# A change to a kernel

A Trainium2 kernel in Tile for eight cores. Each change is traced through the code before it is run; then its result is given, and at the end why.

## The inputs

From the reference program:

~~~python
D_MODEL = 2048
BATCH = 1
SEQ = 256
DEPTH = 1
HEAD_DIM = 128
SB_HEADS = 8
NSA_HEADS = 8
NSA_KV_GROUPS = 2
NSA_HPG = NSA_HEADS // NSA_KV_GROUPS
CMP_BLOCK = 32
CMP_STRIDE = 16
SLC_BLOCK = 64
N_SELECT = 16
WINDOW = 512
Q_BLOCK = 128
SLC_Q_BLOCK = 64
D_FF = 5632
NORM_EPS = 1e-6
NEG_INF = -1e30
FORCED_SCORE = 1e9
IN_SIZES = ([SB_HEADS * HEAD_DIM] * 3 + [NSA_HEADS * HEAD_DIM]
            + [NSA_KV_GROUPS * HEAD_DIM] * 6 + [3 * NSA_HEADS, 2 * D_MODEL])
IN_COLS = sum(IN_SIZES)
kernel_name = "hybrid_stickbreaking_nsa_macaron_block"
_drawn_inputs = setup_float32
def setup_float32(seed: int = 0) -> dict:
    key = jax.random.key(0)
    ks = jax.random.split(key, 22)
    f32 = jnp.float32
    L = DEPTH
    dense = lambda k, shape, fan_in: jax.random.normal(k, shape, f32) * fan_in ** -0.5
    gain = lambda k: 1.0 + 0.02 * jax.random.normal(k, (L, D_MODEL), f32)
    return {
        "x": jax.random.normal(ks[0], (BATCH, SEQ, D_MODEL), f32),
        "ffn1_pre_g": gain(ks[1]),
        "ffn1_w_in": dense(ks[2], (L, D_MODEL, 2 * D_FF), D_MODEL),
        "ffn1_w_out": dense(ks[3], (L, D_FF, D_MODEL), D_FF),
        "ffn1_post_g": gain(ks[4]),
        "mix_pre_g": gain(ks[5]),
        "w_in": dense(ks[6], (L, D_MODEL, IN_COLS), D_MODEL),
        "cmp_pos_k": 0.02 * jax.random.normal(ks[7], (L, CMP_BLOCK, HEAD_DIM), f32),
        "cmp_k_w1": dense(ks[8], (L, CMP_BLOCK * HEAD_DIM, HEAD_DIM), CMP_BLOCK * HEAD_DIM),
        "cmp_k_w2": dense(ks[9], (L, HEAD_DIM, HEAD_DIM), HEAD_DIM),
        "cmp_pos_v": 0.02 * jax.random.normal(ks[10], (L, CMP_BLOCK, HEAD_DIM), f32),
        "cmp_v_w1": dense(ks[11], (L, CMP_BLOCK * HEAD_DIM, HEAD_DIM), CMP_BLOCK * HEAD_DIM),
        "cmp_v_w2": dense(ks[12], (L, HEAD_DIM, HEAD_DIM), HEAD_DIM),
        "w_branch_sb": dense(ks[13], (L, SB_HEADS * HEAD_DIM, D_MODEL), SB_HEADS * HEAD_DIM),
        "w_branch_nsa": dense(ks[14], (L, NSA_HEADS * HEAD_DIM, D_MODEL), NSA_HEADS * HEAD_DIM),
        "w_out": dense(ks[15], (L, D_MODEL, D_MODEL), D_MODEL),
        "mix_post_g": gain(ks[16]),
        "ffn2_pre_g": gain(ks[17]),
        "ffn2_w_in": dense(ks[18], (L, D_MODEL, 2 * D_FF), D_MODEL),
        "ffn2_w_out": dense(ks[19], (L, D_FF, D_MODEL), D_FF),
        "ffn2_post_g": gain(ks[20]),
    }
def setup_float32(seed=0):
    import zlib
    import numpy as np
    out = dict(_drawn_inputs(seed))
    spreads = {}
    factors = {'ffn1_pre_g': 3.527,
     'ffn1_post_g': 5.35,
     'mix_pre_g': 3.046,
     'cmp_pos_k': 28.971,
     'cmp_pos_v': 27.742,
     'mix_post_g': 12.349,
     'ffn2_pre_g': 19.716,
     'ffn2_post_g': 36.948}
    for name, (base, spread) in spreads.items():
        noise = np.random.default_rng([zlib.crc32(name.encode()), seed]).standard_normal(out[name].shape)
        drawn = base * np.exp(spread * noise) if base else spread * noise
        out[name] = __import__('jax').numpy.asarray(drawn.astype(out[name].dtype))
    for name, factor in factors.items():
        out[name] = (out[name] * factor).astype(out[name].dtype)
    return out
def setup_inputs():
    return {k: jnp.asarray(v).astype(jnp.bfloat16) for k, v in setup_float32(0).items()}
~~~

## The kernel

This version passes the check below. Parts that the changes do not touch are left out, as marked.

~~~python
import numpy as np
import ml_dtypes
import concourse.bass as bass
import concourse.tile as tile
from concourse import mybir
bf = mybir.dt.bfloat16
f32 = mybir.dt.float32
A = mybir.AluOpType
AF = mybir.ActivationFunctionType
AX = mybir.AxisListType.X
ET = mybir.EngineType
NB = ml_dtypes.bfloat16
ALL = ("core_a", "core_b", "hbm")
SCALE = 128.0 ** -0.5
NEG = -1e30
EPS = 1e-6
def input_shard_spec():
    c2 = (None, None, ALL)
    c1 = (None, ALL)
    r1 = (None, ALL, None)
    return {
        "ffn2_w_out": c2, "w_branch_sb": c2, "w_branch_nsa": c2, "w_out": c2,
        "ffn1_post_g": c1, "mix_pre_g": c1, "mix_post_g": c1, "ffn2_pre_g": c1, "ffn2_post_g": c1,
        "ffn1_w_out": r1, "cmp_k_w1": r1, "cmp_v_w1": r1, "cmp_pos_k": r1, "cmp_pos_v": r1,
    }
def _common_table():
    i = np.arange(128)
    negtri = -(i[:, None] > i[None, :]).astype(np.float64)
    negones = -np.ones((128, 128))
    past = (i[:, None] < i[None, :]).astype(np.float64)
    negm = np.where(past > 0, 0.0, NEG)
    return np.concatenate([negtri, negones, past, negm], axis=1).astype(NB)
def _sel_table():
    t = np.zeros((128, 4))
    for r in range(8):
        for i, w in enumerate((1.0, 1.0, 2.0, 1.0)):
            t[4 * r + i, i] = w / 2048
    return t.astype(NB)
def _head_table():
# ... lines 40 to 45 left out
        end = np.arange(15) * 16 + 31
# ... lines 47 to 52 left out
    return out.astype(NB)
def kernel(tc, ins, outs):
    nc = tc.nc
    with tc.sbuf_pool(name="sb", bufs=1) as sb, tc.psum_pool(name="ps", bufs=1) as pp:
        with tc.manual_schedule(engines={ET.PE, ET.SP, ET.Activation, ET.DVE, ET.Pool}):
            _body(tc, nc, sb, pp, ins, outs)
def _body(tc, nc, sb, pp, ins, outs):
    x_in = ins["x"][0]
    out = outs[0][0]
    V, S, P, G = nc.vector, nc.scalar, nc.tensor, nc.gpsimd
# ... lines 63 to 66 left out
    def st(shape, dt=f32, name="t", tag="", bufs=None):
        names[name] = names.get(name, 0) + 1
        return sb.tile(shape, dt, name=f"{name}_{names[name]}", tag=tag, bufs=bufs)
    def ps(tag="mm", dt=f32):
        names["ps"] = names.get("ps", 0) + 1
        n = {"mm": 4, "y": 2, "st": 2}[tag]
        return pp.tile([128, 512 if dt == f32 else 1024], dt, name=f"ps_{names['ps']}", tag="p" + tag, bufs=n)
    begun = set()
    def mm(o, l, r, start, stop):
        first = o.tensor.name not in begun
        begun.add(o.tensor.name)
        P.matmul(o, l, r, start=first, stop=stop, skip_group_check=True)
    class Stream:
        def __init__(self, items):
            self.items = items
        def fill(self, n=None):
            n = len(self.items) if n is None else n
            for it in self.items[:n]:
                it()
            self.items = self.items[n:]
# ... lines 87 to 93 left out
    def load_x(e, c, h):
        e.dma_start(out=xt[:, h, c * 1024:(c + 1) * 1024], in_=x_in[h * 128:(h + 1) * 128, c * 1024:(c + 1) * 1024])
    load_x(nc.sync, 0, 0)
    load_x(nc.sync, 0, 1)
    nc.scalar.dma_start(out=gst[0:16, :], in_=ins["ffn1_pre_g"][0].rearrange("(k p) -> k p", p=128))
    load_x(nc.scalar, 1, 0)
    load_x(nc.scalar, 1, 1)
    zeros = st([128, 512], bf, "zeros")
    def warm_up(n):
        p = ps("st")
        for _ in range(n):
            mm(p[:], zeros[:, 0:128], zeros[:], True, True)
    V.memset(zeros[:], 0.0)
    warm_up(6)
    nc.gpsimd.dma_start(out=cst[:], in_=common[:, :])
    gst2 = st([16, 128], bf, "gst2")
    row = 0
    for nm in ("ffn1_post_g", "mix_pre_g", "mix_post_g", "ffn2_pre_g"):
        nc.gpsimd.dma_start(out=gst2[row:row + 2, :], in_=ins[nm][0].rearrange("(k p) -> k p", p=128))
        row += 2
    for nm in ("cmp_pos_k", "cmp_pos_v"):
        nc.gpsimd.dma_start(out=gst2[row:row + 4, :], in_=ins[nm][0])
        row += 4
    pid = nc.sync.partition_id()
    vpid = nc.vector.partition_id()
    negtri, negones, past, negm = (cst[:, i * 128:(i + 1) * 128] for i in range(4))
    eps = st([128, 1], f32, "eps")
    V.memset(eps[:], EPS)
    one = st([128, 1], f32, "one")
    V.memset(one[:], 1.0)
    sel = st([128, 4, 128], f32, "sel")
    selrow = st([128, 4], bf, "selrow")
    nc.gpsimd.dma_start(out=selrow[:], in_=nc.inline_tensor(_sel_table(), "sel_tab")[:, :])
    ones1f = st([128, 128], f32, "ones1f")
    V.memset(ones1f[:], 1.0)
    h1 = st([128, 16, 256], bf, "h1", tag="h8")
    diag = st([128, 2, 128], f32, "diag", tag="xg", bufs=2)
    R1 = st([128, 256], f32, "R1", tag="bt", bufs=2)
    queue = []
    issued = []
    behind = []
    depth = [4]
    def load(dst, src):
        d = nc.sync.dma_start(out=dst, in_=src)
        if behind:
            tc.add_manual_dep(d.ins, behind.pop().ins.name,
                              mybir.DependencyInfo(mybir.DependencyClass.Sync, mybir.DependencyReason.DATA),
                              reason="let the exchange go first")
        n = depth[0]
        if len(issued) >= n:
            tc.add_manual_dep(d.ins, issued[-n].ins.name,
                              mybir.DependencyInfo(mybir.DependencyClass.Sync, mybir.DependencyReason.DATA),
                              reason="pace")
        issued.append(d)
        return d
    def load_wi(w_in):
        wa = st([128, 16, 2, 256], bf, "wia", tag="wia")
        v = w_in[0].rearrange("(k p) (t c) -> p k t c", p=128, t=2)
        for k, n in ((0, 2), (2, 2), (4, 4), (8, 4), (12, 4)):
            for t in range(2):
                load(wa[:, k:k + n, t, :], v[:, k:k + n, t, bass.ds(pid * 704, 256)])
        return wa
    def load_wb(w_in):
        wb = st([128, 16, 960], bf, "wib", tag="wib")
        v = w_in[0].rearrange("(k p) (t c) -> p k t c", p=128, t=2)
        for k in range(0, 16, 2):
            for t in range(2):
                load(wb[:, k:k + 2, t * 512:t * 512 + 448], v[:, k:k + 2, t, bass.ds(pid * 704 + 256, 448)])
        return wb
    def load_wo(w_out, after):
        behind.append(after)
        wo = st([128, 44, 256], bf, "wo", tag="wo")
        v = w_out[0].rearrange("(r q) c -> q r c", q=704)
        v2 = w_out[0].rearrange("(j o q) c -> q j o c", q=704, o=2)
        for m in (2, 3, 5, 4, 0, 1):
            if m < 5:
                for r in range(0, 8, 4):
                    load(wo[:, m * 8 + r:m * 8 + r + 4, :], v[m * 128:(m + 1) * 128, r:r + 4, :])
            else:
                for o in range(2):
                    load(wo[o * 64:(o + 1) * 64, 40:44, :], v2[640:704, :, o, :])
        return wo
    xo = st([128, 2, 256], bf, "xo", tag="kT")
    wa1 = load_wi(ins["ffn1_w_in"])
    nc.sync.dma_start(out=xo[:], in_=x_in.rearrange("(h p) c -> p h c", p=128)[:, :, bass.ds(pid * 256, 256)])
    htab = st([128, 336], bf, "htab")
    nc.sync.dma_start(out=htab[:], in_=heads[bass.ds(pid, 1), :, :].rearrange("o p c -> p (o c)"))
    wb1 = load_wb(ins["ffn1_w_in"])
    wo1 = st([128, 6, 2048], bf, "wo1", tag="wo")
    nc.gpsimd.memset(wo1[64:128, 5, :], 0.0)
    wov1 = ins["ffn1_w_out"][0]
    for c in range(0, 2048, 512):
        load(wo1[:, 0:3, c:c + 512], wov1[0:384, c:c + 512].rearrange("(k p) c -> p k c", p=128))
# ... lines 187 to 189 left out
    wt = st([128, 16, 216], bf, "wt")
    mw = ins["w_in"][0].rearrange("(k p) c -> p k c", p=128)
    j = pid & 3
    g = pid // 4
# ... lines 194 to 204 left out
    for i, nm in enumerate(("k", "v")):
        load(cw1[:, i], ins[f"cmp_{nm}_w1"][0].rearrange("(i d) h -> d i h", d=128))
        load(cw2[:, i], ins[f"cmp_{nm}_w2"][0])
    gpost = st([128, 256], bf, "gpost")
    nc.sync.dma_start(out=gpost[:], in_=ins["ffn2_post_g"][0].partition_broadcast(128))
    act = st([128, 2, 48, 128], bf, "act", tag="act")
    actf = act[:].rearrange("p h s f -> p (h s f)")
    part = lambda h, a, n: actf[:, h * 6144 + a * 128:h * 6144 + (a + n) * 128]
    xh1 = st([128, 2, 8, 2, 128], bf, "xh1")
    stats = [st([128, 128], f32, f"stats{i}") for i in range(4)]
# ... lines 215 to 217 left out
    p0 = ps("st", bf)
    P.transpose(p0[:, 0:16], gst[:], ident[0:16, 0:16])
    V.tensor_copy(gv[:, 0:16], p0[:, 0:16])
    g1, gp1, gn1, gp2, gn2 = gv[:, 0:16], gv[:, 16:18], gv[:, 18:20], gv[:, 20:22], gv[:, 22:24]
    sq4 = st([128, 2, 2], f32, "sq4")
    junk = st([128, 1024], bf, "junk", tag="junk")
    junkv = st([128, 1024], bf, "junkv", tag="mg")
    def x_turn(c, h):
        pt = ps("mm", bf)
        for i in range(8):
            f = c * 8 + i
            P.transpose(pt[:, i * 128:(i + 1) * 128], xt[:, h, f * 128:(f + 1) * 128], ident)
        if h == 0:
            V.tensor_tensor(h1[:, c * 8:(c + 1) * 8, 0:128], pt[:].rearrange("p (a b) -> p a b", a=8),
                            g1[:, c * 8:(c + 1) * 8].unsqueeze(2).to_broadcast([128, 8, 128]), op=A.mult)
        else:
            for i in range(8):
                f = c * 8 + i
                S.activation(h1[:, f, 128:256], pt[:, i * 128:(i + 1) * 128], AF.Copy, scale=g1[:, f:f + 1])
    def x_squares(c, h):
        v = xt[:, h, c * 1024:(c + 1) * 1024]
        if h == 0:
            V.scalar_tensor_tensor(junkv[:], v, 1.0, v, op0=A.mult, op1=A.mult, accum_out=sq4[:, c, 0:1])
        else:
            S.activation(junk[:], v, AF.Square, accum_out=sq4[:, c, 1:2])
    x_turn(0, 0)
    x_turn(0, 1)
    x_turn(1, 0)
    for t in stats:
        V.memset(t[:], 0.0)
    with tc.collective(replica_groups=[list(range(8))],
                       shared_outs=[act[:], xh1[:], *[c[:] for c in cpart], *[s[:] for s in stats], *[f[:] for f in fstat]],
                       sems=60) as cc:
        nsem = [0]
        def send(dst, src, pat="R p f -> S p R f"):
            sem = cc.sems[nsem[0]]
            nsem[0] += 1
            inc = cc.remote_dma_broadcast_einops(dst, src, remote_sem=sem, repeat=pat)
            cc.wait_inc(sem, inc, acquire=[dst])
        def scatter(dst, src):
            sem = cc.sems[nsem[0]]
            nsem[0] += 1
            inc = cc.remote_dma_broadcast_einops(dst, src, remote_sem=sem, rearrange="R p S f -> S p R f")
            cc.wait_inc(sem, inc, acquire=[dst])
        def x_rms():
            ssum = st([128, 2], f32, "ssum")
            V.tensor_tensor(ssum[:], sq4[:, 0], sq4[:, 1], op=A.add)
            rst = st([128, 2], f32, "rst")
            S.activation(rst[:], ssum[:], AF.Ln, bias=eps[:], scale=1.0 / 2048)
            S.activation(rst[:], rst[:], AF.Exp, scale=-0.5)
            S.preload_act_table_set("silu_and_others")
            for h in range(2):
                V.tensor_scalar(diag[:, h], ident, rst[:, h:h + 1], None, op0=A.mult)
        def silu_mul(pg, pu, R, o, shape, by_exp=False):
            t1 = st(shape, f32, "t1", tag="t1", bufs=3)
            V.tensor_tensor(t1[:], pg, R, op=A.mult)
            t2 = st(shape, f32, "t2", tag="t2", bufs=3)
            if by_exp:
                tcl = st(shape, f32, "tcl", tag="sba1")
                V.tensor_scalar(tcl[:], t1[:], -40.0, None, op0=A.max)
                S.activation(tcl[:], tcl[:], AF.Exp, scale=-1.0)
                S.activation(tcl[:], tcl[:], AF.Ln, bias=one[:shape[0]])
                S.activation(tcl[:], tcl[:], AF.Exp, scale=-1.0)
                V.tensor_tensor(t2[:], pu, R, op=A.mult)
                V.tensor_tensor(t1[:], t1[:], t2[:], op=A.mult)
                V.tensor_tensor(o, t1[:], tcl[:], op=A.mult)
                return
            S.activation(t1[:], t1[:], AF.Silu)
            V.tensor_tensor(t2[:], pu, R, op=A.mult)
            V.tensor_tensor(o, t1[:], t2[:], op=A.mult)
        def unit_w(wa, wb, m, k):
            if m < 2:
                return [wa[:, k, t, m * 128:(m + 1) * 128] for t in range(2)]
            if m < 5:
                return [wb[:, k, t * 512 + (m - 2) * 128:t * 512 + (m - 1) * 128] for t in range(2)]
            return [wb[:, k, 384:512]]
        def join_rest(wb, k=0, n=16):
            V.tensor_copy(wb[:, k:k + n, 448:512], wb[:, k:k + n, 896:960])
        def unit_mm(pu, wa, wb, m, rhs, T, ks):
            for k in ks:
                for t, w in enumerate(unit_w(wa, wb, m, k)):
                    mm(pu[:, t * T:(t + 1) * T], w, rhs(k), k == 0, k == 15)
        own = part(0, 32, 12).rearrange("p (m t) -> p m t", m=6)
        def silu_own(pu, m, hs=(0, 2)):
            a, b = hs[0] * 128, hs[1] * 128
            if m < 5:
                silu_mul(pu[:, a:b], pu[:, 256 + a:256 + b], R1[:, a:b], own[:, m, a:b], [128, b - a])
            else:
                silu_mul(pu[0:64, a:b], pu[64:128, a:b], R1[0:64, a:b], own[0:64, 5, a:b], [64, b - a])
        def unit_out(pu, m, R, h, by_exp=False):
            T = 128
            if m < 5:
                a = st([128, T], bf, "au", tag="au", bufs=3)
                silu_mul(pu[:, 0:T], pu[:, T:2 * T], R, a[:], [128, T], by_exp)
                dst = act[:, h, m * 8:(m + 1) * 8]
            else:
                a = st([64, T], bf, "ar", tag="ar", bufs=2)
                silu_mul(pu[0:64, 0:T], pu[64:128, 0:T], R[0:64], a[:], [64, T], by_exp)
                dst = act[0:64, h, 40:48]
            send(dst, a[:])
        def stack_rem(h):
            v = act[:, h, 40:48].rearrange("p (j o) t -> p o j t", o=2)
            V.tensor_copy(v[64:128, 0], v[0:64, 1])
        def wrow(kk):
            return kk if kk < 40 else 40 + (kk - 40) // 2
        def unit_ks(m):
            return range(m * 8, m * 8 + 8) if m < 5 else range(40, 48, 2)
        gg = st([128, 2, 128], bf, "gg")
        pcs = [st([128, 128], bf, f"pc{h}") for h in range(2)]
        rhs1 = lambda k: h1[:, k, :]
        pu = [ps("y"), ps("y")]
        for k0 in range(0, 16, 2):
            for m in range(2):
                unit_mm(pu[m], wa1, wb1, m, rhs1, 256, (k0, k0 + 1))
            if k0 == 0:
                x_squares(0, 1)
                x_turn(1, 1)
                for c in range(2):
                    x_squares(c, 0)
                x_squares(1, 1)
                x_rms()
            if k0 == 12:
                pR = ps("st")
                for h in range(2):
                    mm(pR[:, h * 128:(h + 1) * 128], ones1f[:], diag[:, h], True, True)
                S.copy(R1[:], pR[:, 0:256])
        V.memset(own[64:128, 5], 0.0)
        for m in range(2):
            silu_own(pu[m], m)
        p0 = ps("st", bf)
        P.transpose(p0[:, 0:16], gst2[:], ident[0:16, 0:16])
# ... lines 349 to 357 left out
        def bc2(ap):
            return ap.unsqueeze(1).to_broadcast([128, 2, 128])
# ... lines 360 to 364 left out
        class Bd:
# ... lines 366 to 380 left out
            def squares(self, y):
                self.y = y = y[:, 0:256].rearrange("p (c t) -> p c t", c=2)
                self.sq = st([128, 2, 128], bf, "sq", tag="sq", bufs=2)
                S.activation(self.sq[:], y, AF.Square)
                self.xy = st([128, 2, 128], bf, "xy", tag="xy", bufs=2)
                V.tensor_tensor(self.xy[:], y, self.xgp[:], op=A.mult)
            def rows(self):
                p = ps("st")
                for c in range(2):
                    mm(p[:, 0:128], wcol[:, 3], self.xsq[:, c], c == 0, False)
                for c in range(2):
                    mm(p[:, 0:128], wcol[:, c], self.sq[:, c], False, False)
                for c in range(2):
                    mm(p[:, 0:128], wcol[:, 2], self.xy[:, c], False, c == 1)
                r = st([4, 128], f32, "srow", tag="srow", bufs=2)
                V.tensor_copy(r[:], p[0:4, 0:128])
                send(self.s[0:32, :], r[:], "R p f -> S (R p) f")
                self.t = st([128, 2, 128], f32, "bt", tag="bt", bufs=2)
                self.tg = st([128, 2, 128], f32, "btg", tag="btg", bufs=2)
                for c in range(2):
                    V.tensor_scalar(self.tg[:, c], self.y[:, c], self.gp[:, c:c + 1], self.gn[:, c:c + 1], op0=A.mult, op1=A.mult)
            def keep(self):
                for c in range(2):
                    V.tensor_scalar(self.t[:, c], self.y[:, c], self.gp[:, c:c + 1], None, op0=A.mult)
            def apply(self, also=lambda: None):
                p1, p = ps("st"), ps("st")
                mm(p1[:, 0:128], sel[:, 0], self.s[:], True, True)
                r = st([128, 128], f32, "br", tag="br", bufs=2)
                S.activation(r[:], p1[:, 0:128], AF.Ln, bias=eps[:])
                S.activation(r[:], r[:], AF.Exp, scale=-0.5)
                also()
                for i in range(1, 4):
                    mm(p[:, i * 128:(i + 1) * 128], sel[:, i], self.s[:], True, True)
                V.tensor_tensor(self.tg[:], self.tg[:], bc2(r[:]), op=A.mult)
                xb = st([128, 2, 128], bf, "xb", tag="xb", bufs=2)
                V.tensor_tensor(xb[:], self.tg[:], self.xg[:], op=A.add)
                send(self.xh, xb[:].rearrange("p c t -> p (c t)"))
                self.r, self.p = r, p
            def rnext(self):
                r, p = self.r, self.p
                u = st([128, 128], f32, "bu", tag="bu", bufs=2)
                V.tensor_tensor(u[:], p[:, 128:256], r[:], op=A.mult)
                V.tensor_tensor(u[:], u[:], p[:, 256:384], op=A.add)
                V.tensor_tensor(u[:], u[:], r[:], op=A.mult)
                V.tensor_tensor(u[:], u[:], p[:, 384:512], op=A.add)
                V.tensor_scalar(u[:], u[:], 0.0, None, op0=A.max)
                self.R = st([128, 128], f32, "Rn", tag="Rn", bufs=2)
                S.activation(self.R[:], u[:], AF.Ln, bias=eps[:])
                S.activation(self.R[:], self.R[:], AF.Exp, scale=-0.5)
            def residual(self):
                G.tensor_tensor(self.t[:], self.t[:], bc2(self.r[:]), op=A.mult)
                G.tensor_tensor(self.x, self.t[:], self.xprev, op=A.add)
            def rtok(self):
                Rt = st([128, 1], f32, "Rt", tag="Rt", bufs=2)
                j = st([128, 128], f32, "rj", tag="bu", bufs=2)
                V.scalar_tensor_tensor(j[:], self.R[:], 1.0, ident, op0=A.mult, op1=A.mult, accum_out=Rt[:])
                return Rt
        x1 = st([128, 2, 256], f32, "x1", tag="xres", bufs=2)
        xhf = lambda h: xh1[:, h].rearrange("p r c t -> p r (c t)")
        bdA = Bd(0, 0, gp1, gn1, xown, x1, xhf(0))
        bdB = Bd(1, 1, gp1, gn1, xown, x1, xhf(1))
        V.memset(gg[:], 0.0)
        for t in pcs:
            V.memset(t[:], 0.0)
        pu = {m: ps("mm") for m in (5, 2, 3, 4)}
        for k0 in range(0, 8, 2):
            for m in (2, 3, 4):
                unit_mm(pu[m], wa1, wb1, m, rhs1, 256, (k0, k0 + 1))
        join_rest(wb1)
        def unit_half(m, h):
            a = h * 128
            for k in range(0 if m == 5 else 8, 16):
                for t, w in enumerate(unit_w(wa1, wb1, m, k)):
                    mm(pu[m][:, t * 256 + a:t * 256 + a + 128], w, h1[:, k, a:a + 128], False, False)
            silu_own(pu[m], m, (h, h + 1))
        for m in (2, 5, 3, 4):
            unit_half(m, 0)
        yrecv = [part(h, 0, 16).rearrange("p (r f) -> p r f", r=8) for h in range(2)]
        ysend = [part(h, 16, 16).rearrange("p (r f) -> p r f", r=8) for h in range(2)]
        def part_mm(bank, h, g, ks):
            out = []
            for k in ks:
                for c in range(4):
                    out.append(lambda k=k, c=c: mm(bank[:, c * 128:(c + 1) * 128], wo1[:, k, g * 512 + c * 128:g * 512 + (c + 1) * 128],
                                                   own[:, k, h * 128:(h + 1) * 128], False, False))
            return Stream(out)
        def part_out(bank, h, g):
            dst = ysend[h][:, 2 * g:2 * g + 2].rearrange("p s f -> p (s f)")
            (V.tensor_copy if g % 2 else S.copy)(dst, bank[:])
            if g == 3:
                scatter(yrecv[h], ysend[h])
        def part_sum(h):
            y = ps("y")
            for r in range(8):
                mm(y[:, 0:256], ident, yrecv[h][:, r], r == 0, r == 7)
            return y
# ... lines 477 to 490 left out
        yA = part_sum(0)
        bdA.squares(yA)
        unit_half(4, 1)
        S.preload_act_table_set("natural_log_exp_and_others")
        b0, b1 = ps("mm"), ps("mm")
        bdA.rows()
        m = part_mm(b0, 1, 0, ko[:5])
        m.fill()
# ... lines 499 to 503 left out
        part_out(b1, 1, 1)
        bdA.keep()
        bdA.apply()
        for g in (2, 3):
            bk = ps("mm")
            part_mm(bk, 1, g, ko).fill()
            part_out(bk, 1, g)
        bdA.rnext()
        bdA.residual()
        depth[0] = 3
        wm = st([128, 16, 2, 256], bf, "wm", tag="wo")
        for b in range(2):
# ... lines 516 to 518 left out
        for b, nm in enumerate(("w_branch_sb", "w_branch_nsa")):
            for k in range(0, 8, 4):
                load(wbr[:, b, k:k + 4], ins[nm][0].rearrange("(k p) c -> p k c", p=128)[:, k:k + 4])
        wov = st([128, 16, 256], bf, "wov", tag="h8")
        for k in range(0, 16, 4):
            load(wov[:, k:k + 4], ins["w_out"][0].rearrange("(k p) c -> p k c", p=128)[:, k:k + 4])
        wb2 = load_wb(ins["ffn2_w_in"])
        wa2 = load_wi(ins["ffn2_w_in"])
        qn = st([128, 256], bf, "qn")
        ks = st([128, 256], bf, "ks")
# ... lines 529 to 533 left out
        def xk(h, k):
            return xh1[:, h, k // 2, k % 2, :]
        def feat(pt, i, h):
            a = 128 * max(i - 1, 0)
            return Stream([lambda k=k: mm(pt[:, a:a + 128], wq[:, k, i, :], xk(h, k), k == 0, k == 15)
                           for k in range(16)])
        def sigm(dst, l):
            V.tensor_scalar(l, l, -40.0, None, op0=A.max)
            S.activation(l, l, AF.Exp, scale=-1.0)
            S.activation(l, l, AF.Ln, bias=one[:])
            S.activation(dst, l, AF.Exp, scale=-1.0)
        kva = [part(h, 0, 12).rearrange("p (r f) -> p r f", r=8) for h in range(2)]
        oall = [[part(h, 12 + 8 * b, 8).rearrange("p (r f) -> p r f", r=8) for h in range(2)] for b in range(2)]
        mga = [part(h, 28, 16).rearrange("p (r c t) -> p r c t", r=8, c=2) for h in range(2)]
        def tokmaj(h, pt):
            return Stream([lambda k=k: mm(pt[:, 128:344], xk(h, k), wt[:, k, :], k == 0, k == 15) for k in range(16)])
        def kv_out(h, pk, R, Rt):
            kvp = st([128, 192], bf, "kvp", tag="kvp", bufs=2)
            V.tensor_tensor(kvp[:, 0:128], pk[:, 0:128], R[:], op=A.mult)
            V.tensor_scalar(kvp[:, 128:192], pk[:, 256:320], Rt[:], None, op0=A.mult)
            send(kva[h], kvp[:])
            V.tensor_scalar(vsb[:, h], pk[:, 128:256], Rt[:], None, op0=A.mult)
            gl = st([128, 24], f32, "gl", tag="gl", bufs=2)
            V.tensor_scalar(gl[:], pk[:, 320:344], Rt[:], None, op0=A.mult)
            return gl
        def gate_out(h, gl):
            sigm(gl[:], gl[:])
            def end():
                V.tensor_tensor(gl[:], gl[:], htab[:, 288 + 24 * h:312 + 24 * h], op=A.mult)
                V.tensor_reduce(gall[:, h], gl[:].rearrange("p (b h) -> p b h", b=3), axis=AX, op=A.add)
            return end
        def q_out(h, pq, R):
            s = slice(h * 128, (h + 1) * 128)
            V.scalar_tensor_tensor(qs[:, s], pq[:, 256:384], SCALE, R[:], op0=A.mult, op1=A.mult)
            V.tensor_tensor(ks[:, s], pq[:, 128:256], R[:], op=A.mult)
            V.scalar_tensor_tensor(qn[:, s], pq[:, 0:128], SCALE, R[:], op0=A.mult, op1=A.mult)
        def merge_mm(h, pt):
            return Stream([lambda i=i, k=k: mm(pt[:, i * 128:(i + 1) * 128], wm[:, k, i // 2, (i % 2) * 128:(i % 2 + 1) * 128],
                                               xk(h, k), k == 0, k == 15) for i in range(4) for k in range(16)])
        def merge_out(h, pt, R):
            V.tensor_tensor(mg[:, h], pt[:].rearrange("p (i t) -> p i t", i=4),
                            R[:].unsqueeze(1).to_broadcast([128, 4, 128]), op=A.mult)
            sigm(mg[:, h], mg[:, h])
        osb = st([128, 2, 128], bf, "osb")
        ons = st([128, 2, 128], bf, "ons")
        class SB:
            def __init__(self, h):
                self.h = h
                self.blk = [(h, True)] + ([(0, False)] if h else [])
                self.n = len(self.blk) * 128
            def z(self):
                self.pz = ps("mm")
                for i, (kh, _) in enumerate(self.blk):
                    mm(self.pz[:, i * 128:(i + 1) * 128], ks[:, kh * 128:(kh + 1) * 128],
                       qs[:, self.h * 128:(self.h + 1) * 128], True, True)
                a = st([128, self.n], f32, "sba", tag=f"sba{self.h}")
                S.activation(a[:], self.pz[:, 0:self.n], AF.Abs)
                S.activation(a[:], a[:], AF.Exp, scale=-1.0)
                S.activation(a[:], a[:], AF.Ln, bias=one[:])
                self.a = a
            def logs(self):
                a = self.a
                V.scalar_tensor_tensor(a[:], self.pz[:, 0:self.n], 0.0, a[:], op0=A.max, op1=A.add)
                self.L = st([128, self.n], bf, "sbl", tag=f"sbl{self.h}")
                V.tensor_tensor(self.L[:, 0:128], a[:, 0:128], past, op=A.mult)
                if self.h:
                    V.tensor_copy(self.L[:, 128:256], a[:, 128:256])
                V.tensor_tensor(self.pz[:, 0:self.n], self.pz[:, 0:self.n], a[:], op=A.subtract)
            def suffix(self):
                for i, (_, dg) in enumerate(self.blk):
                    o = self.pz[:, i * 128:(i + 1) * 128]
                    mm(o, negtri, self.L[:, i * 128:(i + 1) * 128], False, False)
                    if dg:
                        mm(o, ident, negm, False, True)
                    else:
                        mm(o, negones, self.L[:, 0:128], False, True)
                self.w = st([128, self.n], bf, "sbw", tag=f"sbw{self.h}")
                S.activation(self.w[:], self.pz[:, 0:self.n], AF.Exp)
            def pv(self):
                p = ps("y")
                for i, (kh, _) in enumerate(self.blk):
                    mm(p[:, 0:128], vsb[:, kh], self.w[:, i * 128:(i + 1) * 128], i == 0, i == len(self.blk) - 1)
                V.tensor_copy(osb[:, self.h], p[:, 0:128])
                send(oall[0][self.h], osb[:, self.h])
        kT = st([128, 2, 256], bf, "kT", tag="kT")
        vT = st([128, 2, 4, 64], bf, "vT")
        vg = vpid // 4
        def own_kv(h):
            V.tensor_copy(kT[:, :, h * 128:(h + 1) * 128], kva[h][:, bass.ds(vg * 4 + 2, 2), 0:128])
            V.tensor_copy(vT[:, h], kva[h][:, bass.ds(vg * 4, 4), 128:192])
# ... lines 624 to 627 left out
        def gather(h):
            src = kva[h].rearrange("p (g s) f -> p g s f", g=2)
            for s in range(2):
                V.tensor_copy(full[:, s, :, h * 128:(h + 1) * 128], src[:, :, s, 0:128])
        def compress(h):
            n = 7 + h
            for s in range(2):
                for i in range(4):
                    V.tensor_scalar(blk[h][:, s, i], full[:, s, :, bass.ds(vpid * 4 + 112 * h + i, n, 16)],
                                    gv[:, 24 + s * 4 + i:25 + s * 4 + i], None, op0=A.add)
        def compress_mm(h):
            n = 7 + h
            p = ps("st")
            for s in range(2):
                for i in range(4):
                    mm(p[:, s * 2 * n:(s + 1) * 2 * n], cw1[:, s, i, :], blk[h][:, s, i].rearrange("p g c -> p (g c)"), i == 0, i == 3)
            c = st([128, 4 * n], f32, "cp", tag="cp")
            V.tensor_copy(c[:], p[:, 0:4 * n])
            send(cpart[h][:], c[:])
        def compress_act(h):
            n = 7 + h
            u = st([128, 2, n], f32, "cu", tag="cu")
            for s in range(2):
                V.tensor_reduce(u[:, s], cpart[h][:, :, bass.ds(vg * n + s * 2 * n, n)].rearrange("p r c -> p c r"), axis=AX, op=A.add)
            w = st([128, 2, n], f32, "cw", tag="cw")
            V.tensor_tensor(w[:], u[:], u[:], op=A.mult)
            V.tensor_scalar(w[:], w[:], 0.044715, 1.0, op0=A.mult, op1=A.add)
            V.tensor_tensor(w[:], w[:], u[:], op=A.mult)
            V.tensor_scalar(w[:], w[:], 1.5957691216057308, -40.0, op0=A.mult, op1=A.max)
            S.activation(w[:], w[:], AF.Exp, scale=-1.0)
            S.activation(w[:], w[:], AF.Ln, bias=one[:])
            S.activation(w[:], w[:], AF.Exp, scale=-1.0)
            return lambda: V.tensor_tensor(gg[:, :, 7 * h:7 * h + n], u[:], w[:], op=A.mult)
        def compress_w2(h):
            n = 7 + h
            p = ps("st")
            mm(p[:, 0:n], cw2[:, 0], gg[:, 0, 7 * h:7 * h + n], True, True)
            mm(p[:, 128:256], gg[:, 1, :], cw2[:, 1], True, True)
            V.tensor_copy(kcT[:, 7 * h:7 * h + n], p[:, 0:n])
            V.tensor_copy(vc[h][:], p[:, 128:256])
        class NSA:
            def __init__(self, h):
                self.h = h
                self.n = 128 * (h + 1)
                self.q = qn[:, h * 128:(h + 1) * 128]
                self.nm = st([128, 3], f32, "nm", tag=f"nm{h}")
                self.sm = st([128, 3], f32, "sm", tag=f"sm{h}")
                self.pr = st([128, 2, 256], bf, "pr", tag="pr", bufs=2)
                self.pc = pcs[h]
                self.D = st([128, 2, 128], bf, "D", tag=f"D{h}")
                self.pT = st([128, 2 * (h + 1), 128], bf, "pT", tag=f"pT{h}")
            def scores(self):
                n = self.n
                p = ps("mm")
                for b in range(2):
                    mm(p[:, b * 256:b * 256 + n], self.q, kT[:, b, 0:n], True, False)
                    mm(p[:, b * 256:b * 256 + n], ident, htab[:, 256 - n:256], False, True)
                v = p[:].rearrange("p (b k) -> p b k", b=2)[:, :, 0:n]
                V.tensor_reduce(self.nm[:, 1:3], v, axis=AX, op=A.max, negate=True)
                for b in range(2):
                    S.activation(self.pr[:, b, 0:n], v[:, b], AF.Exp, bias=self.nm[:, b + 1:b + 2], accum_out=self.sm[:, b + 1:b + 2])
            def dmat(self, bs):
                r = st([128, 3], f32, "rr", tag="rr", bufs=2)
                V.reciprocal(r[:, bs], self.sm[:, bs])
                V.tensor_tensor(r[:, bs], r[:, bs], gall[:, self.h, bs], op=A.mult)
                for b in range(bs.start, bs.stop):
                    V.tensor_scalar(self.D[:, b - 1], ident, r[:, b:b + 1], None, op0=A.mult)
            def trans(self):
                p = ps("mm")
                nb = self.h + 1
                for b in range(2):
                    for k in range(nb):
                        i = b * nb + k
                        mm(p[:, i * 128:(i + 1) * 128], self.pr[:, b, k * 128:(k + 1) * 128], self.D[:, b], True, True)
                V.tensor_copy(self.pT[:, 0:2 * nb].rearrange("p a b -> p (a b)"), p[:, 0:256 * nb])
            def pv(self):
                po = ps("y")
                nb = self.h + 1
                for b in range(2):
                    for k in range(nb):
                        mm(po[:, 0:128], vT[:, k, 2 * b:2 * b + 2, :].rearrange("p a b -> p (a b)"),
                           self.pT[:, b * nb + k], b == 0 and k == 0, False)
                mm(po[:, 0:128], vc[self.h][:], pTc[:, self.h * 128:(self.h + 1) * 128], False, True)
                V.tensor_copy(ons[:, self.h], po[:, 0:128])
                send(oall[1][self.h], ons[:, self.h])
        nmc = st([128, 2], f32, "nmc")
        smc = st([128, 2], f32, "smc")
        Dc = st([128, 2, 128], bf, "Dc")
        pTc = st([128, 256], bf, "pTc")
        def cmp_scores(h):
            n = 7 + 8 * h
            p = ps("st")
            mm(p[:, 0:n], qn[:, h * 128:(h + 1) * 128], kcT[:, 0:n], True, False)
            mm(p[:, 0:n], ident, htab[:, 256 + 16 * h:256 + 16 * h + n], False, True)
            V.tensor_reduce(nmc[:, h:h + 1], p[:, 0:n], axis=AX, op=A.max, negate=True)
            S.activation(pcs[h][:, 0:n], p[:, 0:n], AF.Exp, bias=nmc[:, h:h + 1], accum_out=smc[:, h:h + 1])
            V.reciprocal(smc[:, h:h + 1], smc[:, h:h + 1])
            V.tensor_tensor(smc[:, h:h + 1], smc[:, h:h + 1], gall[:, h, 0:1], op=A.mult)
            V.tensor_scalar(Dc[:, h], ident, smc[:, h:h + 1], None, op0=A.mult)
        def cmp_trans(h):
            p = ps("st")
            mm(p[:, 0:128], pcs[h][:], Dc[:, h], True, True)
            V.tensor_copy(pTc[:, h * 128:(h + 1) * 128], p[:, 0:128])
        pb = {}
        def branch_mm(b, h):
            p = pb[b, h] = ps("y")
            for c in range(2):
                for k in range(8):
                    mm(p[:, c * 128:(c + 1) * 128], wbr[:, b, k, c * 128:(c + 1) * 128], oall[b][h][:, k], k == 0, k == 7)
        def gated(b, h):
            V.tensor_tensor(mg[:, h, 2 * b:2 * b + 2], mg[:, h, 2 * b:2 * b + 2],
                            pb[b, h][:, 0:256].rearrange("p (i t) -> p i t", i=2), op=A.mult)
        def merged(h):
            gated(1, h)
            m = st([128, 256], bf, "mgd", tag="mgd", bufs=2)
            mv = mg[:, h].rearrange("p i t -> p (i t)")
            V.tensor_tensor(m[:], mv[:, 0:256], mv[:, 256:512], op=A.add)
            send(mga[h].rearrange("p r c t -> p r (c t)"), m[:])
        def proj(h):
            y = ps("y")
            for k in range(16):
                for c in range(2):
                    mm(y[:, c * 128:(c + 1) * 128], wov[:, k, c * 128:(c + 1) * 128], mga[h][:, k // 2, k % 2, :], k == 0, k == 15)
            return y
        sA, sB = SB(0), SB(1)
        nA, nB = NSA(0), NSA(1)
        pk, pq = ps("mm"), ps("mm")
        feat(pk, 0, 0).fill()
        tokmaj(0, pk).fill()
        RA = bdA.R
        gl = kv_out(0, pk, RA, bdA.rtok())
        gate_out(0, gl)()
        feat(pq, 1, 0).fill()
# ... lines 761 to 770 left out
        pgA = ps("mm")
# ... lines 772 to 785 left out
        bdB.rnext()
        sA.pv()
        pk, pq = ps("mm"), ps("mm")
        feat(pk, 0, 1).fill()
        tokmaj(1, pk).fill()
        gg0()
        RB = bdB.R
# ... lines 793 to 800 left out
        mA.fill(6)
        nA.pv()
        mA.fill()
        bdB.keep()
# ... lines 805 to 821 left out
        xhf2 = lambda h: xh2[:, h].rearrange("p r c t -> p r (c t)")
        bdA = Bd(0, 2, gp2, gn2, x1, x2, xhf2(0))
        sB.z()
        gg1 = compress_act(1)
        nB.scores()
        pgB = ps("mm")
        mB = merge_mm(1, pgB)
        mB.fill(12)
        gg1()
        sB.logs()
        yA = proj(0)
        compress_w2(1)
        bdA.squares(yA)
        sB.suffix()
        mB.fill(4)
        bdA.rows()
        cmp_scores(1)
        nB.dmat(slice(1, 3))
        mB.fill(10)
        cmp_trans(1)
        nB.trans()
        mB.fill(8)
        sB.pv()
        nB.pv()
        bdA.keep()
        mB.fill(12)
        bdA.apply()
        mB.fill()
        bdA.rnext()
        merge_out(1, pgB, RB)
        bdA.residual()
        branch_mm(0, 1)
        branch_mm(1, 1)
        gated(0, 1)
        merged(1)
        bdB = Bd(1, 3, gp2, gn2, x1, x2, xhf2(1))
        def xk2(h):
            return lambda k: xh2[:, h, k // 2, k % 2, :]
        def ffn2_unit(h, m, ks=range(16), pm=None):
            pm = pm or ps("mm")
            unit_mm(pm, wa2, wb2, m, xk2(h), 128, ks)
            return pm
        pm = ffn2_unit(0, 2)
        unit_out(pm, 2, bdA.R[:], 0, True)
        join_rest(wb2)
        pm = ffn2_unit(0, 3)
        unit_out(pm, 3, bdA.R[:], 0, True)
        yB = proj(1)
        bdB.squares(yB)
        pm = ffn2_unit(0, 5, range(0, 12))
        bdB.rows()
        ffn2_unit(0, 5, range(12, 16), pm)
        unit_out(pm, 5, bdA.R[:], 0, True)
        bdB.keep()
        pm = ffn2_unit(0, 4)
        bdB.apply()
        depth[0] = 4
        wo2 = load_wo(ins["ffn2_w_out"], cc.last_trigger)
        bdB.rnext()
        S.preload_act_table_set("silu_and_others")
        unit_out(pm, 4, bdA.R[:], 0)
        bdB.residual()
        for m in (0, 1):
            pm = ffn2_unit(0, m)
            unit_out(pm, m, bdA.R[:], 0)
        RB = bdB.R
        identf = st([128, 128], f32, "identf", tag="sba0")
        V.tensor_copy(identf[:], ident)
        gpf = st([128, 256], f32, "gpf", tag="btg", bufs=2)
        V.tensor_scalar(gpf[:], gpost[:], 0.5, None, op0=A.mult)
        xtok = st([128, 2, 256], f32, "xtok", tag="mg")
        for m in (2, 3, 5, 4, 0, 1):
            pm = ffn2_unit(1, m)
            unit_out(pm, m, RB[:], 1)
            if m == 5:
                for h in range(2):
                    p = ps("st")
                    for c in range(2):
                        mm(p[:, c * 128:(c + 1) * 128], x2[:, c, h * 128:(h + 1) * 128], identf[:], True, True)
                    S.copy(xtok[:, h], p[:, 0:256])
        fin = [xh1[:, h].rearrange("p r c t -> p r (c t)") for h in range(2)]
        S.preload_act_table_set("natural_log_exp_and_others")
        def down2(h):
            y = ps("y")
            ms = (2, 3, 5, 4, 0, 1)
            for m in ms:
                for kk in unit_ks(m):
                    mm(y[:, 0:256], act[:, h, kk], wo2[:, wrow(kk), :],
                       m == 2 and kk == 16, m == 1 and kk == 15)
            part = st([128, 1], f32, "fpart", tag="fpart", bufs=2)
            fj = st([128, 256], bf, "fj", tag="sq", bufs=2)
            S.activation(fj[:], y[:, 0:256], AF.Square, accum_out=part[:])
            send(fstat[h][:], part[:])
            yg = st([128, 256], f32, "yg", tag="bt", bufs=2)
            V.tensor_tensor(yg[:], y[:, 0:256], gpf[:], op=A.mult)
            return yg
        def rms(h):
            r = st([128, 1], f32, "fr", tag="fr", bufs=2)
            V.tensor_reduce(r[:], fstat[h][:].rearrange("p r o -> p (r o)"), axis=AX, op=A.add)
            S.activation(r[:], r[:], AF.Ln, bias=eps[:], scale=1.0 / 2048)
            S.activation(r[:], r[:], AF.Exp, scale=-0.5)
            return r
        stack_rem(0)
        yg = down2(0)
        stack_rem(1)
        ys = [ps("mm"), ps("mm")]
        yq = [part(0, 8 * c, 8).rearrange("p (r t) -> p r t", r=8) for c in range(2)]
        part1 = st([128, 2], f32, "fpart1")
        def down_cols(c):
            for m in (2, 3, 5, 4, 0, 1):
                for kk in unit_ks(m):
                    mm(ys[c][:, 0:128], act[:, 1, kk], wo2[:, wrow(kk), c * 128:(c + 1) * 128],
                       m == 2 and kk == 16, m == 1 and kk == 15)
        def cols_out(c):
            fj = st([128, 128], bf, "fj", tag="sq", bufs=2)
            S.activation(fj[:], ys[c][:, 0:128], AF.Square, accum_out=part1[:, c:c + 1])
            yc = st([128, 128], bf, "yc", tag="au", bufs=3)
            V.tensor_tensor(yc[:], ys[c][:, 0:128], gpf[:, c * 128:(c + 1) * 128], op=A.mult)
            if c == 1:
                send(fstat[1][:], part1[:])
            send(yq[c], yc[:])
        down_cols(0)
        r = rms(0)
        fo = st([128, 256], bf, "fo", tag="fo", bufs=2)
        V.scalar_tensor_tensor(fo[:], yg[:], r[:], xtok[:, 0], op0=A.mult, op1=A.add)
        send(fin[0], fo[:])
        nc.sync.dma_start(out=out[0:128, :], in_=fin[0].rearrange("p r f -> p (r f)"))
        xr = st([128, 256], bf, "fo", tag="fo", bufs=2)
        V.tensor_copy(xr[:], xtok[:, 1])
        send(fin[1], xr[:])
        cols_out(0)
        down_cols(1)
        cols_out(1)
        warm_up(5)
        r = rms(1)
        Df = st([128, 128], bf, "Df", tag="xb", bufs=2)
        V.tensor_scalar(Df[:], ident, r[:], None, op0=A.mult)
        fo1 = st([128, 8, 2, 128], bf, "fo1", tag="x8")
        xv = fin[1].rearrange("p r (c t) -> p r c t", c=2)
        for b in range(2):
            p = ps("y")
            a = 4 + 2 * b
            pv = p[:].rearrange("p (r c t) -> p r c t", r=2, c=2)
            mm(p[:], ident, fin[1][:, a:a + 2], True, False)
            for c in range(2):
                mm(pv[:, :, c], Df[:], yq[c][:, a:a + 2], False, c == 1)
            S.copy(fo1[:, a:a + 2].rearrange("p r c t -> p (r c t)"), p[:])
        for c in range(2):
            V.scalar_tensor_tensor(fo1[:, 0:4, c], yq[c][:, 0:4], r[:], xv[:, 0:4, c], op0=A.mult, op1=A.add)
        for b in range(2):
            (nc.sync, nc.scalar)[b].dma_start(out=out[128:256, b * 1024:(b + 1) * 1024],
                                              in_=fo1[:, 4 * b:4 * b + 4].rearrange("p r c t -> p (r c t)"))
~~~

## The check

Each version is built for the chip and then run in the instruction-level simulator with its race detector on. The run must end, and the outputs must be finite and agree with the reference within bounds. A version can fail by a data race, a semaphore race, a deadlock, NaN or inf, wrong values, a read of memory that it has not written, or a refusal by the build. The simulator fills memory that was never written with NaN and refuses most reads of bytes that still belong to an earlier tile. Tile gives a tile its slot at its first write; tiles of one tag take their slots in the order in which the code first writes them, while other ready work may be reordered; a deadlock over slots is found when the kernel is built.

## Change 1, to the kernel above

~~~diff
--- before.py
+++ after.py
@@ -133,17 +133,16 @@
     issued = []
     behind = []
     depth = [4]
+    def after(d, trigger):
+        tc.add_manual_dep(d.ins, trigger.ins.name,
+                          mybir.DependencyInfo(mybir.DependencyClass.Sync, mybir.DependencyReason.DATA),
+                          reason="let the other transfer go first")
     def load(dst, src):
         d = nc.sync.dma_start(out=dst, in_=src)
         if behind:
-            tc.add_manual_dep(d.ins, behind.pop().ins.name,
-                              mybir.DependencyInfo(mybir.DependencyClass.Sync, mybir.DependencyReason.DATA),
-                              reason="let the exchange go first")
-        n = depth[0]
-        if len(issued) >= n:
-            tc.add_manual_dep(d.ins, issued[-n].ins.name,
-                              mybir.DependencyInfo(mybir.DependencyClass.Sync, mybir.DependencyReason.DATA),
-                              reason="pace")
+            after(d, behind.pop())
+        if len(issued) >= depth[0]:
+            after(d, issued[-depth[0]])
         issued.append(d)
         return d
     def load_wi(w_in):
@@ -254,6 +253,15 @@
             nsem[0] += 1
             inc = cc.remote_dma_broadcast_einops(dst, src, remote_sem=sem, repeat=pat)
             cc.wait_inc(sem, inc, acquire=[dst])
+        def send_group(n):
+            sem = cc.sems[nsem[0]]
+            nsem[0] += 1
+            got = []
+            def one(dst, src):
+                got.append((dst, cc.remote_dma_broadcast_einops(dst, src, remote_sem=sem, repeat="R p f -> S p R f")))
+                if len(got) == n:
+                    cc.wait_inc(sem, sum(i for _, i in got), acquire=[d for d, _ in got])
+            return one
         def scatter(dst, src):
             sem = cc.sems[nsem[0]]
             nsem[0] += 1
@@ -304,7 +312,7 @@
                 silu_mul(pu[:, a:b], pu[:, 256 + a:256 + b], R1[:, a:b], own[:, m, a:b], [128, b - a])
             else:
                 silu_mul(pu[0:64, a:b], pu[64:128, a:b], R1[0:64, a:b], own[0:64, 5, a:b], [64, b - a])
-        def unit_out(pu, m, R, h, by_exp=False):
+        def unit_out(pu, m, R, h, by_exp=False, send=send):
             T = 128
             if m < 5:
                 a = st([128, T], bf, "au", tag="au", bufs=3)
@@ -861,17 +869,18 @@
             pm = pm or ps("mm")
             unit_mm(pm, wa2, wb2, m, xk2(h), 128, ks)
             return pm
+        group = send_group(6)
         pm = ffn2_unit(0, 2)
-        unit_out(pm, 2, bdA.R[:], 0, True)
+        unit_out(pm, 2, bdA.R[:], 0, True, send=group)
         join_rest(wb2)
         pm = ffn2_unit(0, 3)
-        unit_out(pm, 3, bdA.R[:], 0, True)
+        unit_out(pm, 3, bdA.R[:], 0, True, send=group)
         yB = proj(1)
         bdB.squares(yB)
         pm = ffn2_unit(0, 5, range(0, 12))
         bdB.rows()
         ffn2_unit(0, 5, range(12, 16), pm)
-        unit_out(pm, 5, bdA.R[:], 0, True)
+        unit_out(pm, 5, bdA.R[:], 0, True, send=group)
         bdB.keep()
         pm = ffn2_unit(0, 4)
         bdB.apply()
@@ -879,11 +888,11 @@
         wo2 = load_wo(ins["ffn2_w_out"], cc.last_trigger)
         bdB.rnext()
         S.preload_act_table_set("silu_and_others")
-        unit_out(pm, 4, bdA.R[:], 0)
+        unit_out(pm, 4, bdA.R[:], 0, send=group)
         bdB.residual()
         for m in (0, 1):
             pm = ffn2_unit(0, m)
-            unit_out(pm, m, bdA.R[:], 0)
+            unit_out(pm, m, bdA.R[:], 0, send=group)
         RB = bdB.R
         identf = st([128, 128], f32, "identf", tag="sba0")
         V.tensor_copy(identf[:], ident)
@@ -945,29 +954,32 @@
         fo = st([128, 256], bf, "fo", tag="fo", bufs=2)
         V.scalar_tensor_tensor(fo[:], yg[:], r[:], xtok[:, 0], op0=A.mult, op1=A.add)
         send(fin[0], fo[:])
-        nc.sync.dma_start(out=out[0:128, :], in_=fin[0].rearrange("p r f -> p (r f)"))
         xr = st([128, 256], bf, "fo", tag="fo", bufs=2)
         V.tensor_copy(xr[:], xtok[:, 1])
         send(fin[1], xr[:])
         cols_out(0)
         down_cols(1)
         cols_out(1)
+        d = nc.sync.dma_start(out=out[0:128, :], in_=fin[0].rearrange("p r f -> p (r f)"))
+        after(d, cc.last_trigger)
         warm_up(5)
         r = rms(1)
         Df = st([128, 128], bf, "Df", tag="xb", bufs=2)
         V.tensor_scalar(Df[:], ident, r[:], None, op0=A.mult)
         fo1 = st([128, 8, 2, 128], bf, "fo1", tag="x8")
         xv = fin[1].rearrange("p r (c t) -> p r c t", c=2)
+        yv = part(0, 0, 16).rearrange("p (c r t) -> p r c t", c=2, r=8)
+        def store(e, a):
+            e.dma_start(out=out[128:256, a * 256:(a + 2) * 256], in_=fo1[:, a:a + 2].rearrange("p r c t -> p (r c t)"))
         for b in range(2):
+            a = 4 + 2 * b
             p = ps("y")
-            a = 4 + 2 * b
             pv = p[:].rearrange("p (r c t) -> p r c t", r=2, c=2)
             mm(p[:], ident, fin[1][:, a:a + 2], True, False)
             for c in range(2):
                 mm(pv[:, :, c], Df[:], yq[c][:, a:a + 2], False, c == 1)
             S.copy(fo1[:, a:a + 2].rearrange("p r c t -> p (r c t)"), p[:])
-        for c in range(2):
-            V.scalar_tensor_tensor(fo1[:, 0:4, c], yq[c][:, 0:4], r[:], xv[:, 0:4, c], op0=A.mult, op1=A.add)
-        for b in range(2):
-            (nc.sync, nc.scalar)[b].dma_start(out=out[128:256, b * 1024:(b + 1) * 1024],
-                                              in_=fo1[:, 4 * b:4 * b + 4].rearrange("p r c t -> p (r c t)"))
+            a = 2 * b
+            V.scalar_tensor_tensor(fo1[:, a:a + 2], yv[:, a:a + 2], r[:], xv[:, a:a + 2], op0=A.mult, op1=A.add)
+            store(nc.sync, a)
+            store(nc.scalar if b else nc.sync, a + 4)
~~~

### Trace

1. The hunks in order.
 - `after(d, trigger)` is factored out of `load`. The two manual dependencies keep their targets and only the reason text differs.
 - `send_group(n)`: one semaphore for `n` broadcasts, with one `wait_inc` after the nth.
 - `unit_out` gains `send=send`.
 - The six h = 0 calls of `unit_out` in the second FFN pass `send=group`. They touch `act[:, 0, 0:48]`.
 - The store of rows 0:128 moves behind `cols_out(1)` with a dependency on `cc.last_trigger`.
 - The tail: a new view `yv` of `act` half 0, slots 0-15. The combine on DVE goes from two instructions (one per `c`, four ranks each) to two instructions (two ranks each, both `c`). Four 512-column stores replace two of 1024.

2. `load` and the name `after`. `load_wo(w_out, after)` has a parameter of that name, but it only does `behind.append(after)`. `load` resolves `after` in the scope of `_body`, so the function is what it calls. With `depth[0] = 4`, the fifth load depends on `issued[-4]`, the first, as before. After `depth[0] = 3` it is `issued[-3]`. The pop of `behind` still precedes the pacing. Same edges.

3. Group count. The calls with `send=group` are m = 2, 3, 5, 4, 0, 1: six. `got` has length 1 after m = 2, 3 after m = 5, and 6 after m = 1. Only then does `cc.wait_inc(sem, sum(...), acquire=[...])` run. Each `unit_out` calls `send(dst, a[:])` with two arguments, which `one(dst, src)` takes. The default `send=send` binds the function defined earlier in the same block. The h = 1 units use it.

4. Can a partial set of increments meet the group's wait? If one broadcast yields `inc` at a receiver, the wait is for 6·`inc`, and all six broadcasts together deliver exactly 6·`inc`. There is no intermediate wait on that semaphore, and `nsem` has already advanced, so `bdB.rows`, `bdB.apply` and later sends take others. The Trainium skill warns that two DMAs in flight on one semaphore can fill a smaller threshold between them; here the threshold is the whole total, so nothing less meets it. Closed. Five fewer semaphores are used out of 60.

5. Does anything read `act` half 0 before the group wait? Between m = 2 and m = 1 the code runs `join_rest(wb2)`, `proj(1)` on `mga[1]` (half 1), `bdB` steps on `stats[3]` and `xh2`, and loads of `wo2`. None reads `act[:, 0]`. The first readers are `stack_rem(0)` (slots 40-47) and `down2(0)`, written after `group` has closed. All six destinations are in the `acquire` list, m = 5 as `act[0:64, 0, 40:48]`.

6. Source slots. Tag "au" has three buffers: m = 2, 3, 4 take them, and m = 0 reuses that of m = 2, while the group's wait comes later. Would m = 0 need the group's wait? That wait counts arrivals at the destination. Slot release concerns the local transfer's reading of its source, which Tile tracks on the sending instruction. No printed line ties it to `wait_inc`. No cycle is shown.

7. Overwritten destinations. m = 0 and 1 write slots 0-15, formerly `kva[0]` (0-11) and part of `oall[0][0]` (12-19). Their readers on every core precede the `xh2` data that each sender's matmul needs. The group leaves the triggers where they were. Later `yq[0]` and `yq[1]` overwrite slots 0-15. They are sent after `rms(0)`, which needs `fstat[0]` from every core, and each of those follows `down2(0)` on its core. That chain is intact.

8. The moved store. `fin[0]` is `xh1[:, 0]`. After `send(fin[0], fo[:])` the only other write to `xh1` is `send(fin[1], ...)`, half 1. The store therefore reads stable data and still depends on the acquire of `fin[0]`. `after(d, cc.last_trigger)` names the trigger of `send(yq[1], yc[:])`, the last send in `cols_out(1)`. That trigger needs `down_cols(1)`, whose weights were loaded long before, so it does not wait for this store. No cycle.

9. The view `yv`. `part(0, 0, 16)` is columns 0:2048 of `actf`. With `c=2, r=8`, t is 128 and element (r, c, t) lies at c·1024 + r·128 + t. `yq[c]` starts at 8c·128 = 1024c with rank step 128. The addresses agree. `part` inside `down2` is a local of that function and does not rebind the lambda.

10. The tail loop, b = 0: PE and ScalarE fill `fo1[:, 4:6]`, DVE fills `fo1[:, 0:2]`, and the stores cover columns 0:512 and 1024:1536. b = 1: `fo1[:, 6:8]` and `fo1[:, 2:4]`, columns 512:1024 and 1536:2048. Every column is stored once, after its own writer. The two "y" banks belong to separate trips.

11. Operand legality of the new DVE instruction:
 `V.scalar_tensor_tensor(fo1[:, a:a + 2], yv[:, a:a + 2], r[:], xv[:, a:a + 2], ...)`.
 Free patterns [step, count]: `fo1` is [256,2],[128,2],[1,128], which merges to [1,512]. `xv` merges likewise. `yv` is [128,2],[1024,2],[1,128]. The step 128 over two ranks does not meet 1024, and [1024,2],[1,128] is not contiguous. So `yv` needs three free dims and cannot be reduced.
 Before the change, `yq[c][:, 0:4]` was contiguous, and `fo1[:, 0:4, c]` and `xv[:, 0:4, c]` were [256,4],[1,128]: two at most. The other printed calls of this instruction (`x_squares`, `logs`, `rtok`, `q_out`, `fo`) have one free dim each.

12. Does the instruction have room for three dims per tensor? The Trainium skill gives 64-byte instructions, and names the plain two-tensor layout as three 3-D patterns with no immediate. With a 4-byte address and 16-bit steps and counts, a 3-D pattern is 4 + 6 + 6 = 16 bytes, and three make 48 of 64 beside opcode, semaphore fields and dtypes. `scalar_tensor_tensor` also carries a scalar field (`r[:]` here) and a second op. That points to narrower patterns, 2-D at 12 bytes each. The Trainium skill does not state this instruction's own layout, so the limit is inferred. A 3-D `yv` would then be refused when the instruction is built.

13. Other legality in that instruction: both inputs and the output are SBUF starting at partition 0, `r` is a `[128, 1]` fp32 scalar, and the in-place question does not arise. Only the dim count stays open.

14. Weighing. The group semaphore, the moved store, the new view's addresses and the four stores all close on their own lines. What remains is the three-dim `yv` operand, which the old per-`c` loop avoided. If the layout is 2-D, the refusal is certain and comes at build time, before any race could be seen. If it takes three dims, the version should pass. The forecast leans to a build refusal, with a large remainder for a pass.

Verdict before the run: the build refuses it (chance of passing: 44 in 100).

### Result

The version was refused by the build.

~~~text
AssertionError: scalar_tensor_tensor: in0 lowers to [[12288, 128], [128, 2], [1024, 2], [1, 128]], which has 3 free dimensions of more than one element; the compiler back end takes at most two besides the partition dimension (contiguous dimensions merge: slice or rearrange the operand so that they do, or issue one scalar_tensor_tensor per outer index) (the compiler back end: "ScalarTensorTensor instruction requires 2D or 3D inputs")
~~~

## Trying a fix

Steps 11 and 12 found this fault. The message's in0 is `yv[:, a:a + 2]`: [128, 2] over ranks, [1024, 2] over `c`, [1, 128] over tokens, with row step [12288, 128]. Fixing `c` in each instruction leaves at most two free dimensions and keeps the two-rank pieces.

~~~diff
--- before.py
+++ after.py
@@ -969,5 +969,4 @@
         fo1 = st([128, 8, 2, 128], bf, "fo1", tag="x8")
         xv = fin[1].rearrange("p r (c t) -> p r c t", c=2)
-        yv = part(0, 0, 16).rearrange("p (c r t) -> p r c t", c=2, r=8)
         def store(e, a):
             e.dma_start(out=out[128:256, a * 256:(a + 2) * 256], in_=fo1[:, a:a + 2].rearrange("p r c t -> p (r c t)"))
@@ -981,5 +980,6 @@
             S.copy(fo1[:, a:a + 2].rearrange("p r c t -> p (r c t)"), p[:])
             a = 2 * b
-            V.scalar_tensor_tensor(fo1[:, a:a + 2], yv[:, a:a + 2], r[:], xv[:, a:a + 2], op0=A.mult, op1=A.add)
+            for c in range(2):
+                V.scalar_tensor_tensor(fo1[:, a:a + 2, c], yq[c][:, a:a + 2], r[:], xv[:, a:a + 2, c], op0=A.mult, op1=A.add)
             store(nc.sync, a)
             store(nc.scalar if b else nc.sync, a + 4)
~~~

In0 becomes one run of 256 elements; the output and `xv` have [256, 2] and [1, 128], the shape the earlier kernel used with four ranks. The four instructions write each of ranks 0 to 3 once per `c`, before their stores. No tile or semaphore is added. The remaining risk is a fault the build refusal hid, in the six-broadcast group or in the moved store with its dependency. Both traced clean, so a pass is likely. Chance of passing: 86 in 100.

The patched version passed the check.

The run confirms that the build accepts the operands taken one `c` at a time, and that the grouped semaphore, the moved store and the four stores pass together; no hunk was tested alone, and the patched version was not run on a chip. The patch cures the fault. It gives up only the fold over `c`: DVE issues four instructions of two ranks and one half each, where the change had two.

## Why change 1 failed

The deciding rule comes from the build's message: an operand of `scalar_tensor_tensor` may keep at most two free dimensions of more than one element, counted after contiguous ones merge. Before the change, one instruction per `c` protected these lines: `yq[c][:, 0:4]` is one contiguous run, and the output and `xv` keep two dimensions. The buffer holds the column halves one after the other, while the view asks for ranks first.

On a chip. The build refuses this version, so no program exists and nothing reaches a chip.

The trace in hindsight. The forecast was right. Step 11 decided it by lowering the operand and showing that no pair merges. Step 12 inferred the limit from a byte count of pattern fields; the message now fixes it at two. Steps 3 to 8 and 10 took the grouped semaphore, the moved store and the split stores as sound. The patched version keeps all three and passed, so the check bears those steps out together.

To carry over. When several `scalar_tensor_tensor` calls are folded into one over a permuted view, write each operand as step and count pairs, merge the contiguous ones, and see whether more than two free dimensions of more than one element remain.
